# A change to a kernel

A Trainium2 kernel in Tile. Each change is traced through the code before it is run; then its result is given, and at the end why.

## The inputs

From the reference program:

~~~python
D_MODEL = 1024
BATCH = 1
SEQ = 256
DEPTH = 2
SGU_CHUNK = 128
SGU_GROUPS = 4
SGU_WIDTH = 512
SGU_GROUP_W = SGU_WIDTH // SGU_GROUPS
SSM_WIDTH = 512
SSM_GROUP = 16
SSM_GROUPS = SSM_WIDTH // SSM_GROUP
SSM_STATE = 64
DT_MIN = 0.001
DT_MAX = 0.1
ATT_HEADS = 8
HEAD_DIM = 64
ATT_WIDTH = ATT_HEADS * HEAD_DIM
MOBA_BLOCK = 256
MOBA_TOPK = 3
Q_CHUNK = 128
N_BRANCH = 3
IN_COLS = 2 * SGU_WIDTH + SSM_WIDTH + 3 * ATT_WIDTH + N_BRANCH * D_MODEL
D_FF = -(-8 * D_MODEL // (3 * 256)) * 256
DN_ALPHA = (2 * DEPTH) ** 0.25
DN_BETA = (8 * DEPTH) ** -0.25
LN_EPS = 1e-5
NEG_INF = -1e30
DEPTH_2 = 1
CTX_LEN = 256
GRID_W = 64
H_M = 8
D_HM = 64
W_M = H_M * D_HM
H_R = 8
D_HR = 64
W_R = H_R * D_HR
MIX_W = W_M + W_R
W_LORA = 64
A_LORA = 64
G_LORA = 128
CONV_K = 3
CONV_CH = 2 * W_M + 3 * W_R
SECTION_WIDTHS = (W_M, W_M, W_R, W_R, W_R, W_M, W_M, 4 * H_M, W_LORA, W_LORA, A_LORA, G_LORA)
IN_COLS_2 = sum(SECTION_WIDTHS)
CHUNK = 64
N_GROUPS = 4
E_PER_GROUP = 8
def setup_inputs(seed=0):
    out = dict(first_inputs(seed))
    for name, value in second_inputs(seed + 1).items():
        if name != "x":
            out[name + "_2"] = value
    return out
def setup_inputs(seed=0):
    import zlib
    import numpy as np
    out = dict(_drawn_inputs(seed))
    spreads = {}
    factors = {'sgu_ln_g': 5.478,
     'sgu_ln_b': 7.02,
     'sgu_b': 4.491,
     'ssm_lambda_re': 64.0,
     'ssm_lambda_im': 28.896,
     'ssm_log_dt': 27.24,
     'ssm_b_re': 37.44,
     'ssm_b_im': 35.856,
     'ssm_c_re': 23.56,
     'ssm_c_im': 30.296,
     'glu_b': 25.149,
     'm_bias_i_2': 3.523,
     'm_norm_w_2': 3.095,
     'r_kk_2': 35.754,
     'r_ka_2': 3.331,
     'r_norm_w_2': 3.056,
     'r_norm_b_2': 14.485,
     'ln2_b_2': 2.823,
     'rt_g_b_2': 4.578,
     'rt_e_b_2': 12.711}
    for name, (base, spread) in spreads.items():
        noise = np.random.default_rng([zlib.crc32(name.encode()), seed]).standard_normal(out[name].shape)
        drawn = base * np.exp(spread * noise) if base else spread * noise
        out[name] = jnp.asarray(drawn.astype(out[name].dtype))
    for name, factor in factors.items():
        out[name] = (out[name] * factor).astype(out[name].dtype)
    return out
~~~

## The kernel

This version passes the check below. Parts that the changes do not touch are left out, as marked.

~~~python
import math
from contextlib import ExitStack, contextmanager
import concourse.bass as bass
import concourse.tile as tile
from concourse import mybir
from concourse._compat import with_exitstack
F32 = mybir.dt.float32
F32R = mybir.dt.float32r
BF16 = mybir.dt.bfloat16
I32 = mybir.dt.int32
AF = mybir.ActivationFunctionType
# ... lines 12 to 17 stand in the diff
RSQRT_MAGIC = float(0x5F3759DF)
GELU_C = math.sqrt(2.0 / math.pi)
def bc(ap, n):
    return ap.unsqueeze(len(ap.shape)).to_broadcast(list(ap.shape) + [n])
def f32(ap):
    return ap.bitcast(F32)
class Kern:
    def __init__(self, ctx, tc):
# ... lines 26 to 28 left out
        self.sp = ctx.enter_context(tc.tile_pool(name="small", bufs=2, reuse_waits="tile"))
# ... lines 30 to 44 left out
    def raws(self, n):
        self.n += 1
        with self.tc.tile_pool(name=f"raw{self.n}", bufs=1, reuse_waits="tile") as self.wp:
# ... lines 48 to 50 left out
    def parts(self, n):
        self.n += 1
        with self.tc.tile_pool(name=f"parts{self.n}", bufs=1, reuse_waits="tile") as self.hp:
# ... lines 54 to 56 left out
    def banks(self, **n):
        self.n += 1
        with self.tc.tile_pool(name=f"psum{self.n}", bufs=1, space=bass.MemoryType.PSUM, reuse_waits="tile") as self.pp:
# ... lines 60 to 68 left out
    def step(self, gen, tags, rate):
        old, self.tags = self.tags, tags
        alive = all([next(gen, self) is not self for _ in range(rate)])
# ... lines 72 to 75 left out
    def run(self, gen):
        for _ in gen:
            self.tick()
    def finish(self, gen):
        for o in self.others:
            if o[0] is gen:
                while self.step(*o):
                    pass
        self.others = [o for o in self.others if o[0] is not gen]
    def mm(self, out, lhsT, rhs, start=True, stop=True):
# ... lines 86 to 94 left out
    def ts(self, out, a, s1, op0, s2=None, op1=None):
        if op1 is None:
            self.nc.vector.tensor_scalar(out=out, in0=a, scalar1=s1, scalar2=None, op0=op0)
        else:
            self.nc.vector.tensor_scalar(out=out, in0=a, scalar1=s1, scalar2=s2, op0=op0, op1=op1)
# ... lines 100 to 103 left out
    def split(self, hi, lo, src, scale=None):
        if scale is None:
# ... lines 106 to 115 left out
        raw = self.wp.tile([P, a, b], F32, tag="raw", name=f"raw{self.n}", bufs=self.RAW)
# ... lines 117 to 122 left out
            hi.append(self.hp.tile([P, g, b], F32R, tag="whi", name=f"whi{self.n}_{i}", bufs=2 * self.HL))
# ... lines 124 to 129 left out
    def mm3(self, out, lh, ll, rh, rl, start, stop):
        self.mm(out, lh, rh, start=start, stop=False)
        self.mm(out, lh, rl, start=False, stop=False)
        self.mm(out, ll, rh, start=False, stop=stop)
    def proj_T(self, w, x, evac, tag="acc"):
# ... lines 135 to 153 left out
    def proj_N(self, w, x, evac, tag="acc"):
# ... lines 155 to 157 left out
        for c in range(N // 512):
            ps = [self.psum(tag=tag) for _ in range(2)]
            for kh in range(kc):
                hi, lo = self.load_w(w[kh * 512:(kh + 1) * 512, c * 512:(c + 1) * 512]
                                     .rearrange("(k p) c -> p k c", p=P), 4, 512)
                for k in range(4):
                    kk = kh * 4 + k
                    for h in range(2):
                        ts_ = slice(h * P, h * P + P)
                        o = ps[h]
                        ah, al = self.col(xh, kk)[:, ts_], self.col(xl, kk)[:, ts_]
                        self.mm(o, ah, hi(k), start=kk == 0, stop=False)
                        self.mm(o, ah, lo(k), start=False, stop=False)
                        self.mm(o, al, hi(k), start=False, stop=kk == kc * 4 - 1)
# ... lines 172 to 188 left out
        at, starts = 0, []
# ... lines 190 to 202 left out
    def ln_stats(self, x, width, eps, name):
# ... lines 204 to 210 left out
        rs = self.sp.tile([P, 2], F32, tag="ln_rs", name=f"rs_{name}")
# ... lines 212 to 214 left out
        for i in range(3):
            self.stt(t, y, a, y, ALU.mult, ALU.mult)
            self.stt(y if i < 2 else rs[:, 0:1], t, 1.5, y, ALU.add, ALU.mult)
        self.stt(rs[:, 1:2], mv[:, 0:1], -1.0, rs[:, 0:1], ALU.mult, ALU.mult)
        return mv, rs
    def bcast_row(self, out, row):
        self.nc.sync.dma_start(out, row.unsqueeze(0).to_broadcast([P, row.shape[0]]))
# ... lines 222 to 230 left out
class Residual:
    def __init__(self, kk, x_old, alpha, name, xp):
        self.kk, self.x_old, self.alpha, self.name, self.xp = kk, x_old, alpha, name, xp
        self.x = x_old
    def add(self, h, c, ps):
        s = slice(c * 512, (c + 1) * 512)
        self.kk.stt(self.x[:, h, s], self.x_old[:, h, s], self.alpha, ps, ALU.mult, ALU.add)
# ... lines 238 to 241 left out
    def norm(self, eps):
        kk = self.kk
        self.xn = self.xp.tile([P, 2, D], F32, tag="xn", name=f"xn_{self.name}", bufs=1)
        for h in range(2):
            _, rs = kk.ln_stats(self.x[:, h], D, eps, f"{self.name}{h}")
            kk.act(self.xn[:, h], self.x[:, h], AF.Identity, scale=rs[:, 0:1], bias=rs[:, 1:2])
        return self.xn
    def affine(self):
        kk = self.kk
# ... lines 251 to 254 left out
def to_T(kk, xn, gT, bT, name, xp):
# ... lines 256 to 258 left out
    for b in range(4):
# ... lines 260 to 266 left out
        if gT is None:
# ... lines 268 to 274 left out
class Block1:
# ... lines 276 to 280 left out
    EPS = 1e-5
    def __init__(self, kk, a, xp, half):
        self.kk, self.a, self.xp, self.half = kk, a, xp, half
# ... lines 284 to 287 left out
        nd_i = kk.wp.tile([P, 384], I32, tag="raw", name="nd_i", bufs=kk.RAW)
# ... lines 289 to 292 left out
        for at, n, base in ((0, P, 0), (P, T, P)):
# ... lines 294 to 308 left out
        nc.vector.tensor_reduce(out=self.odd[:, 1:2], in_=b16[:, 0:4], axis=AX.X, op=ALU.add)
        kk.ts(self.odd[:, 0:1], self.odd[:, 1:2], -1.0, ALU.mult, 1.0, ALU.add)
    def load(self, l, dma):
        kk, a, sp = self.kk, self.a, self.xp
        raw = sp.tile([96, P], F32, tag="s5raw", name=f"s5raw{l}", bufs=1)
# ... lines 314 to 319 left out
        for i, n in enumerate(("ssm_b_re", "ssm_b_im")):
# ... lines 321 to 323 left out
        for i, n in enumerate(("ssm_c_re", "ssm_c_im")):
            dma(cc[:, i], a[n][l].rearrange("(q g) h p -> (g h) q p", q=4))
        self.loaded = (raw, dtr, bb, cc)
    def s5_params(self, l):
        kk, a = self.kk, self.a
        nc, sp = kk.nc, self.mp
        raw, dtr, bb, cc = self.loaded
# ... lines 331 to 337 left out
        dt, th, r, s1, c1, cr, ci, m, t0, t1, are, t2, lre, lim = (w[:, i] for i in range(14))
# ... lines 339 to 354 left out
        kk.act(t0, th, AF.Sin, scale=0.5)
# ... lines 356 to 383 left out
        tmp = sp.tile([P, 16, 8], F32, tag="s5tmp", name=f"s5tmp{l}", bufs=1)
        for tab, n, at in ((small, 4, 1), (big, 3, 5)):
            nc.vector.memset(tab[:, 0, :, 0:1], 1.0)
            nc.vector.memset(tab[:, 1, :, 0:1], 0.0)
            for i in range(n):
# ... lines 389 to 391 left out
                C2, S2, tm = tab[:, 0, :, v:2 * v], tab[:, 1, :, v:2 * v], tmp[:, :, 0:v]
# ... lines 393 to 429 left out
    def s5_quartet(self, l, q, pr, u, y, dcol):
        kk = self.kk
# ... lines 432 to 473 left out
        bg = [bc(pr["big"][:, i, j4], 16) for i in range(2)]
        kk.tt(v4(cos), bg[0], sm[0])
        kk.tt(v4(t0), bg[1], sm[1])
        kk.tt(cos, cos, t0, ALU.subtract)
        yield
        kk.tt(v4(sin), bg[0], sm[1])
        kk.tt(v4(t0), bg[1], sm[0])
# ... lines 481 to 512 left out
        for j in range(4):
            s = slice(32 * j, 32 * j + 32)
            for i, h in enumerate((hr, hi)):
# ... lines 516 to 523 left out
        kk = self.kk
        th = self.a4("th", (P, 8, T), tag="th", bufs=1)
        return th, kk.proj_T(w, xT, lambda m, ps: kk.act(th[:, m], ps, AF.Tanh, scale=0.5))
    def branch(self, w, th, br, merged, first):
        kk = self.kk
# ... lines 529 to 534 left out
        kk.run(kk.proj_T(w, br, ev))
    def br_tiles(self, n):
        return (self.a4(f"brh{n}", dt=F32R, tag="brh", bufs=1), self.a4(f"brl{n}", dt=F32R, tag="brl", bufs=1))
    def attention(self, l, qT, kz, v, br):
        kk = self.kk
        nc, sp = kk.nc, self.mp
        for b in range(4):
# ... lines 542 to 544 left out
            for i in range(2):
# ... lines 546 to 550 left out
                for hf, s in ((0, slice(0, P)), (1, slice(P, 384))):
                    c = 2 * i + hf
                    nc.vector.tensor_reduce(out=st[:, 0, c:c + 1], in_=sc[:, i, s], axis=AX.X, op=ALU.max)
# ... lines 554 to 578 left out
    def sgu(self, l, u, v, br):
        kk, a = self.kk, self.a
# ... lines 581 to 583 left out
        bs, wT = (cs[:, i].rearrange("p (g t) -> p g t", g=4) for i in (2, 3))
        kk.bcast_row(g, a["sgu_ln_g"][l])
        kk.bcast_row(b, a["sgu_ln_b"][l])
        kk.gp(bs, a["sgu_b"][l].unsqueeze(0).to_broadcast([P, 4, P]))
# ... lines 588 to 593 left out
        for n in range(2):
            _, rs = kk.ln_stats(v[:, n], 512, self.EPS, f"sgu{l}{n}")
            kk.ts(v[:, n], v[:, n], rs[:, 0:1], ALU.mult, rs[:, 1:2], ALU.add)
# ... lines 597 to 599 left out
        for i in range(2):
# ... lines 601 to 606 left out
            kk.tt(m, ps.rearrange("p (g n t) -> p g n t", g=2, n=2),
                  bs[:, 2 * i:2 * i + 2].unsqueeze(2).to_broadcast([P, 2, 2, P]), ALU.add)
# ... lines 609 to 612 left out
    def s5(self, l, pr, u, y, vec, at_d):
        kk = self.kk
        for q in range(4):
            yield from self.s5_quartet(l, q, pr, u[:, q], y[:, q], vec[:, at_d + q:at_d + q + 1])
# ... lines 617 to 619 left out
        kk, a = self.kk, self.a
# ... lines 621 to 631 left out
    BG = {"mm": "bg", "acc": "bg", "pu": "bg"}
    def vectors(self, l):
        a = self.a
        return self.kk.vec_load([a[n][l] for n in ("ln1_g", "ln1_b", "ln2_g", "ln2_b", "ssm_d", "glu_b")], f"b1_{l}")
    def mixer(self, l, xT, vec, at):
        kk, a, xp = self.kk, self.a, self.xp
        nc = kk.nc
        w_in = a["w_in"][l]
        with kk.tc.tile_pool(name=f"mix{l}", bufs=1, reuse_waits="tile") as mp:
# ... lines 641 to 643 left out
            kk.run(kk.proj_T(w_in[:, 1024:1536], xT, lambda m, ps: nc.scalar.copy(
# ... lines 645 to 648 left out
            kk.run(kk.proj_T(w_in[:, 1536:2048], xT, lambda m, ps: kk.act(qT[:, m], ps, AF.Copy, scale=0.125)))
# ... lines 650 to 653 left out
            kk.run(kk.proj_T(w_in[:, 2048:2560], xT, ev_k))
            v = self.a4("v", (P, 2, 512))
            kk.run(kk.proj_N(w_in[:, 2560:3072], xT, lambda h, c, ps: nc.scalar.copy(v[:, h], ps)))
# ... lines 657 to 659 left out
            kk.run(g)
# ... lines 661 to 664 left out
            kk.run(kk.proj_T(w_in[:, 0:512], xT, lambda m, ps: kk.gelu(u[:, m], ps, [P, T], mp)))
            vs = self.a4("sv", (P, 2, 512))
            kk.run(kk.proj_N(w_in[:, 512:1024], xT, lambda h, c, ps: kk.gelu(vs[:, h], ps, [P, 512], mp)))
# ... lines 668 to 670 left out
            kk.run(g)
# ... lines 672 to 678 left out
            kk.run(self.glu(l, y, br, vec, at[5]))
            kk.run(g)
# ... lines 681 to 686 left out
    def rest(self, l, x, mix, vec, at, beside, rate):
        kk, a, xp = self.kk, self.a, self.xp
        with kk.tc.tile_pool(name=f"ffn{l}", bufs=1, reuse_waits="tile") as fp:
# ... lines 690 to 692 left out
            kk.run(kk.proj_N(a["w_out"][l], mix, res.add))
# ... lines 694 to 704 left out
    def ffn(self, l, xT, old, res, fp):
        kk, a = self.kk, self.a
        w1, w3, w2 = a["ffn_w1"][l], a["ffn_w3"][l], a["ffn_w2"][l]
        xh, xl = xT
        acc = [[kk.psum(tag="acc") for _ in range(2)] for _ in range(2)]
# ... lines 710 to 729 left out
        def down(c, hh, hl):
            hi, lo = kk.load_w(w2[c * 256:(c + 1) * 256].rearrange("(k p) c -> p k c", p=P), 2, 1024)
            for k in range(2):
                for h in range(2):
                    ts_ = slice(h * P, h * P + P)
                    for c2 in range(2):
                        o = acc[h][c2]
# ... lines 737 to 750 left out
class Block2:
# ... lines 752 to 755 left out
    EPS = 1e-6
# ... lines 757 to 762 left out
    def __init__(self, kk, a, half):
        self.kk, self.a, self.half = kk, a, half
        self.dp = kk.ctx.enter_context(kk.tc.tile_pool(name="dram", bufs=1, space=bass.MemoryType.DRAM))
        cp = kk.cp
        self.have = set()
# ... lines 768 to 773 left out
    def consts(self):
        kk, a = self.kk, self.a
# ... lines 776 to 794 left out
        nc.vector.tensor_reduce(out=self.eye16, in_=kk.ident.rearrange("p (b j) -> p j b", j=16), axis=AX.X, op=ALU.add)
# ... lines 796 to 799 left out
        for d in range(2):
            t = cp.tile([P, 2, 64], F32, name=f"mt{d}_{v}")
# ... lines 802 to 828 left out
    def gate_consts(self):
        kk, a = self.kk, self.a
# ... lines 831 to 842 left out
        for d in range(2):
            for j, n in enumerate(("m_bias_i_2", "m_bias_f_2")):
                nc.sync.dma_start(self.gbias[32 * d:32 * d + 8, j:j + 1], a[n][0, d].unsqueeze(1))
    def t_(self, pool, name, shape, dt=F32, tag=None, bufs=1):
        self.kk.n += 1
        return pool.tile(list(shape), dt, tag=tag or name, name=f"{name}{self.kk.n}", bufs=bufs)
    def ada(self, j0, j1):
        kk, a, cp = self.kk, self.a, self.kk.cp
        nc = kk.nc
        w, b = a["w_ada_2"][0], a["b_ada_2"][0]
        with kk.tc.tile_pool(name=f"ada{j0}", bufs=1, reuse_waits="tile") as ap, kk.const(ap):
# ... lines 854 to 869 left out
            for j in range(j0, j1):
                s, h = j // 2, j % 2
                ps = kk.psum(tag="acc")
                for kh in range(2):
                    kk.n += 1
                    raw = kk.wp.tile([P, 4, 512], F32, tag="raw", name=f"raw{kk.n}", bufs=kk.RAW)
# ... lines 876 to 882 left out
                tmp = self.t_(ap, "ada_tmp", [P, 512])
                nc.scalar.copy(tmp, ps)
                if s not in (2, 5):
                    ps = kk.psum()
                    for q in range(4):
                        kk.tr(ps[:, q * P:(q + 1) * P], tmp[:, q * P:(q + 1) * P])
                    nc.vector.tensor_reduce(
                        out=self.modT[:, s, 4 * h:4 * h + 4],
                        in_=ps.rearrange("p (q g r) -> p q r g", q=4, g=4)[:, :, 0:2], axis=AX.X, op=ALU.add)
# ... lines 892 to 898 stand in the diff
                yield
            for s in range(j0 // 2, j1 // 2):
                if s not in (2, 5):
                    i = 8 * s - 4 * j0
                    kk.stt(self.modT[:, s], self.modT[:, s], 1.0 if s in (1, 4) else 0.0, bc(bT[:, i:i + 8], 2),
                           ALU.add, ALU.add)
    def mod_cols(self, which, pool):
# ... lines 906 to 909 left out
    def taps_load(self):
        kk = self.kk
# ... lines 912 to 914 left out
        return [kk.vec_load([w], f"cw{i}_{kk.n}") for i, w in enumerate((cw[0:n0], cw[n0:9 * self.CONV_CH]))]
# ... lines 916 to 922 left out
        kk, a = self.kk, self.a
# ... lines 924 to 927 left out
    def small_done(self, loaded, lat):
        kk, a = self.kk, self.a
# ... lines 930 to 934 left out
        if lat:
            self.gB = self.t_(kk.cp, "gB", [P, 512])
            nc.sync.dma_start(self.gB, a["r_gB_2"][0])
        v, at = kk.vec_done(loaded)
        self.v = {n: v[:, s:s + 4] for n, s in zip(("w00", "w01", "a0", "kk", "ka", "bonus", "gw", "gb", "mw"), at)}
        sc = self.t_(kk.cp, "rsc", [P, 5, 4])
        for j, n in enumerate(("w00", "w01", "a0")):
# ... lines 942 to 947 left out
    def conv(self, out, src, blk, grid):
        kk = self.kk
        R, W = (4, 64) if grid else (1, 256)
        o = out.rearrange("p (r w) -> p r w", r=R)
        s = src.rearrange("p (r w) -> p r w", r=R)
        kk.act(out, src, AF.Copy, scale=self.tap(1, 1, blk))
        for i in range(3) if grid else (1,):
            for j in range(3):
# ... lines 956 to 959 left out
                c0, c1 = max(0, -dj), W - max(0, dj)
                kk.stt(o[:, r0:r1, c0:c1], s[:, r0 + di:r1 + di, c0 + dj:c1 + dj], self.tap(i, j, blk),
                       o[:, r0:r1, c0:c1], ALU.mult, ALU.add)
    def conv_proj(self, out, w, xT, blk0, grid, pool, then=None):
        kk = self.kk
        def ev(m, ps):
            t = self.t_(pool, "cv_in", [P, T], bufs=3)
            kk.nc.scalar.copy(t, ps)
            o = out[:, m] if then is None else self.t_(pool, "cv_out", [P, T], bufs=2)
            self.conv(o, t, blk0 + m, grid)
            if then is not None:
                then(m, o)
        yield from kk.proj_T(w, xT, ev)
    def silu(self, x, scale, pool):
        kk = self.kk
        t = self.t_(pool, "silu_t", [P, T], bufs=2)
        kk.act(t, x, AF.Tanh, scale=0.5)
        kk.stt(t, t, 1.0, x, ALU.add, ALU.mult)
        kk.act(t, t, AF.Copy, scale=0.5 * scale)
        return t
    def tail(self, seg, xT, pool, mp, lat):
        kk, a = self.kk, self.a
# ... lines 982 to 984 left out
        nw = 4 if lat else 3
        banks = [kk.psum(tag="acc") for _ in range(2)]
        ps = [banks[i // 2][:, (i % 2) * T:(i % 2) * T + T] for i in range(nw)]
# ... lines 988 to 1002 left out
        if lat:
# ... lines 1004 to 1016 left out
        kk.act(t, t, AF.Exp, scale=-1.0)
        kk.act(t, t, AF.Ln, bias=1.0)
# ... lines 1019 to 1031 left out
        kk = self.kk
        ps = kk.psum()
        for h in range(2):
            kk.tr(ps[:, h * 64:h * 64 + 64], rows[:, h * P:(h + 1) * P])
        t = self.t_(pool, name, [P, 2, 64])
        kk.nc.vector.tensor_copy(t, ps[:, 0:P].rearrange("p (h r) -> p h r", h=2))
        return t
    def v_aug(self, v, w, xT):
        kk = self.kk
# ... lines 1041 to 1047 stand in the diff
        kha = self.t_(pool, "rw_kha", [P, 4, T])
        kmod = self.t_(pool, "rw_kmod", [P, 4, T])
        ss = kk.psum()
        for b in range(4):
            kap = self.t_(tp, "rw_kap", [P, T], tag="lw")
# ... lines 1053 to 1061 stand in the diff
            kk.stt(t_, t_, -0.5, a_, ALU.mult, ALU.mult)
            kk.stt(r_, t_, 1.5, r_, ALU.add, ALU.mult)
        for b in range(4):
            ps = kk.psum()
            kk.mm(ps[:, 0:T], self.hselT[:, b], r_)
            kk.mm(ps[:, T:2 * T], self.aB[:, b * P:(b + 1) * P], seg["la"])
            av = self.t_(tp, "rw_a", [P, T], tag="cum")
            kk.act(av, ps[:, T:2 * T], AF.Tanh, scale=0.5, bias=self.v["a0h"][:, b:b + 1])
            kk.ts(av, av, 0.5, ALU.mult, 0.5, ALU.add)
            km = self.t_(tp, "rw_km", [P, T], tag="ef")
            kk.ts(km, av, self.v["ka"][:, b:b + 1], ALU.mult, self.v["1-ka"][:, b:b + 1], ALU.add)
            kk.tt(kmod[:, b], km, rk[:, b])
            kk.stt(rk[:, b], rk[:, b], self.v["-kk"][:, b:b + 1], ps[:, 0:T], ALU.mult, ALU.mult)
            kk.stt(kha[:, b], rk[:, b], -1.0, av, ALU.mult, ALU.mult)
            yield
        seg["kha"], seg["kmod"] = kha, kmod
        vz = self.t_(pool, "rw_vz", [P, 4, 4, P])
        for b in range(4):
            ps = kk.psum()
            for h in range(2):
                kk.tr(ps[:, h * P:(h + 1) * P], seg["rv"][:, b, h * P:(h + 1) * P])
            for c in range(4):
                o = 64 * (c % 2)
                nc.scalar.copy(vz[64:128, b, c], ps[o:o + 64, (c // 2) * P:(c // 2 + 1) * P])
            yield
        seg["vz"] = vz
    def lanes(self, work):
        kk, i = self.kk, 0
        while work:
# ... lines 1091 to 1103 stand in the diff
        work, n = [], len(bs)
        N16 = t("N16", [P, n, 4, 16])
        R16 = t("R16", [P, n, 4, 16])
        c4 = lambda x: x.rearrange("p (c t) -> p c t", c=4)
        for bi, b in enumerate(bs):
            ps = kk.psum()
            kk.mm(ps[:, 0:T], self.wB[64 * d:64 * d + 64, b * P:(b + 1) * P], seg["tw"][64 * d:64 * d + 64])
            lw = short("lw", [P, T])
            kk.act(lw, ps[:, 0:T], AF.Tanh, scale=0.5, bias=self.v[f"w0{d}h"][:, b:b + 1])
            kk.ts(lw, lw, -0.5 * self.DECAY, ALU.mult, -0.5 * self.DECAY, ALU.add)
            c = short("cum", [P, T])
            rv = (lambda x: x) if d == 0 else (lambda x: x[:, ::-1])
            nc.vector.tensor_tensor_scan(out=rv(c), data0=rv(self.reset[d]), data1=rv(lw), initial=0.0,
                                         op0=ALU.mult, op1=ALU.add)
            kk.tt(lw, c, lw, ALU.subtract)
            kk.act(lw, lw, AF.Exp)
            ef = short("ef", [P, T])
            kk.tt(c4(ef), c4(c)[:, :, end:end + 1].to_broadcast([P, 4, 64]), c4(c), ALU.subtract)
# ... lines 1122 to 1128 stand in the diff
            rl = None
            if lat:
                ep = short("ep", [P, T], "lw")
                kk.act(ep, c, AF.Exp)
                rl = t("RL", [P, 4, 2, 64], n)
                kk.tt(ep, seg["rr"][:, b], ep)
                for h in range(2):
                    kk.act(rl[:, :, h], c4(ep), AF.Copy, scale=self.half[:, h:h + 1])
# ... lines 1137 to 1139 left out
            for j, key in enumerate(("kha", "kmod")):
                kk.tt(bk[:, :, j], c4(seg[key][:, b]), c4(c))
                kk.tt(bt[:, :, j], c4(seg[key][:, b]), c4(ef))
            btT = t("BTT", [P, 4, P], n)
# ... lines 1144 to 1147 left out
            mt = t("MT", [P, 4, 2, P] if lat else [P, 4, 2, 64], n)
            msk = self.mt_mask[d]
            for q in range(2):
                ps = kk.psum()
                w = P if lat else 64
                pv = ps[:, 0:4 * w].rearrange("p (c h t) -> p c h t", c=2, h=2)
                for c_ in range(2):
                    lhs = bk[:, 2 * q + c_].rearrange("p a b -> p (a b)")
                    kk.mm(pv[:, c_, :, 0:64], lhs, al[:, 2 * q + c_])
                    if lat:
                        kk.mm(pv[:, c_, :, 64:128], lhs, rl[:, 2 * q + c_])
                mv = mt[:, 2 * q:2 * q + 2].rearrange("p c h t -> p (c h) t")
                kk.tt(mv, ps[:, 0:4 * w].rearrange("p (x t) -> p x t", x=4),
                      msk.rearrange("p a b -> p (a b)")[:, 0:w].unsqueeze(1).to_broadcast([P, 4, w]))
            lt = t("LT", [P, 4, 64], n)
            for h in range(2):
                nc.vector.tensor_copy(lt[64 * h:64 * h + 64], mt[0:64, :, h, 0:64])
            n16 = short("n16t", [P, 4, 4, 16], "lw")
            kk.tt(n16, lt.rearrange("p c (b j) -> p c b j", j=16),
                  self.bm4.unsqueeze(1).unsqueeze(3).to_broadcast([P, 4, 4, 16]))
            nc.vector.tensor_reduce(out=N16[:, bi], in_=n16.rearrange("p c b j -> p c j b"), axis=AX.X, op=ALU.add)
            work.append((b, al, rl, btT, mt, lt, pc))
            yield
        Rv = R16.rearrange("p b c j -> p (b c) j")
        Nv = N16.rearrange("p b c j -> p (b c) j")
        nc.vector.tensor_copy(Rv, self.eye16.unsqueeze(1).to_broadcast([P, 4 * n, 16]))
        for i in (range(15, 0, -1) if d == 0 else range(0, 15)):
            j = slice(i, 16) if d == 0 else slice(0, i + 1)
            B = t("Bsh", [P, 4 * n, 16])[:, :, j]
            nc.vector.stream_shuffle(out=B, in_=Rv[:, :, j], mask=[i] * 16 + [16 + i] * 16)
            kk.tt(B, B, Nv[:, :, i:i + 1].to_broadcast(list(B.shape)))
# ... lines 1179 to 1187 stand in the diff
        S = self.S[d][:, b]
        t = lambda name, shape, tag=None: self.t_(pool, name, shape, tag=tag)
        flat = lambda x: x.rearrange("p c t -> p (c t)")
        C = range(4)
        def four(f):
            ps = kk.psum()
            for c in C:
                f(c, ps[:, c * P:(c + 1) * P])
            return ps
        RB = t("RB", [P, 4, P])
        kk.tt(RB.rearrange("p c (b j) -> p c b j", j=16), R16.unsqueeze(2).to_broadcast([P, 4, 8, 16]),
              self.bd16.rearrange("p (b j) -> p b j", j=16).unsqueeze(1).to_broadcast([P, 4, 8, 16]))
        LB = []
        for m in (self.m32, self.m64):
            LB.append(t("LB", [P, 4, P]))
            kk.tt(LB[-1].rearrange("p c (h t) -> p c h t", h=2), lt.unsqueeze(2).to_broadcast([P, 4, 2, 64]),
                  m.rearrange("p (h t) -> p h t", h=2).unsqueeze(1).to_broadcast([P, 4, 2, 64]))
        T16 = t("T16", [P, 4, P])
        ps = four(lambda c, o: kk.tr(o, RB[:, c]))
        nc.scalar.copy(flat(T16), ps)
        X = t("X", [P, 4, P])
        ps = four(lambda c, o: kk.mm(o, LB[0][:, c], T16[:, c]))
        nc.scalar.copy(flat(X), ps)
        ps = four(lambda c, o: kk.mm(o, X[:, c], RB[:, c]))
        kk.tt(flat(RB), flat(RB), ps, ALU.add)
        yield
        T16 = t("T16", [P, 4, P])
        ps = four(lambda c, o: kk.tr(o, RB[:, c]))
        nc.scalar.copy(flat(T16), ps)
        X2 = t("X", [P, 4, P])
        ps = four(lambda c, o: kk.mm(o, LB[1][:, c], T16[:, c]))
        nc.scalar.copy(flat(X2), ps)
        ps = four(lambda c, o: kk.mm(o, X2[:, c], RB[:, c]))
        kk.tt(flat(RB), flat(RB), ps, ALU.add)
        yield
        AB = t("AB", [P, 4, P], "X")
        ps = four(lambda c, o: kk.tr(o, al[:, c].rearrange("p h t -> p (h t)")))
        nc.scalar.copy(flat(AB), ps)
        GT = t("GT", [P, 4, P], "LB")
        ps = four(lambda c, o: kk.mm(o, AB[:, c], RB[:, c]))
# ... lines 1228 to 1234 stand in the diff
                kk.mm(ps[64 * h:64 * h + 64, c * 64:c * 64 + 64], mt[64:128, c, h, 0:64], vz[64:128, c, 64 * h:64 * h + 64])
        nc.scalar.copy(flat(W), ps[:, 0:256])
# ... lines 1237 to 1243 stand in the diff
        order = list(C if d == 0 else reversed(C))
        SS = t("SS", [P, 4, 64], "T16")
        nc.scalar.copy(SS[:, 0], S)
        st = [SS[:, i] for i in range(4)] + [S]
        for i, c in enumerate(order):
            pu = kk.psum(tag="pu")
            for h in range(2):
                kk.mm(pu[0:64, hs[h]], RB[:, c, hs[h]], W[:, c], start=h == 0, stop=False)
            for h in range(2):
                kk.mm(pu[0:64, hs[h]], GT[:, c, hs[h]], st[i], start=False, stop=h == 1)
            nc.scalar.copy(UV[0:64, c], pu[0:64, 0:P])
            pS = kk.psum(tag="pu")
            for h in range(2):
                kk.mm(pS[hs[h], 0:64], BTT[:, c, hs[h]], UV[:, c, hs[h]])
            kk.stt(st[i + 1], st[i], pc[:, c:c + 1], pS[:, 0:64], ALU.mult, ALU.add)
            yield
        if y is not None:
            py = kk.psum(tag="py")
            for i, c in enumerate(order):
                o = 64 * (c % 2)
                for h in range(2):
                    yo = py[o:o + 64, (c // 2) * P + 64 * h:(c // 2) * P + 64 * h + 64]
                    kk.mm(yo, rl[:, c, h], st[i], start=True, stop=False)
                    kk.mm(yo, mt[:, c, h, 64:128], UV[:, c, hs[h]], start=False, stop=True)
            yb = y[:, :, b * P:(b + 1) * P]
            pv = py[:, 0:T].rearrange("p (f e) -> p f e", f=2)
# ... lines 1270 to 1274 left out
    def headnorm(self, x, eps, pool):
        kk = self.kk
        nc = kk.nc
        for hf in range(2):
            xv = x[:, hf].rearrange("p (h d) -> p h d", d=64)
            st = self.t_(pool, "hn_st", [P, 3, 8], bufs=2)
            nc.vector.tensor_reduce(out=st[:, 0], in_=xv, axis=AX.X, op=ALU.add)
# ... lines 1282 to 1285 left out
            nc.vector.tensor_reduce(out=st[:, 1], in_=sq.rearrange("p (h d) -> p h d", d=64), axis=AX.X, op=ALU.add)
# ... lines 1287 to 1289 left out
    def context(self):
        kk, a = self.kk, self.a
# ... lines 1292 to 1296 left out
        with kk.tc.tile_pool(name="ctx_m", bufs=1, reuse_waits="tile") as mp:
# ... lines 1298 to 1302 left out
            for h in range(2):
                _, rs = kk.ln_stats(x[:, h], D, self.EPS, f"ctx{h}")
                kk.ts(x[:, h], x[:, h], rs[:, 0:1], ALU.mult, rs[:, 1:2], ALU.add)
            yield from self.ada(0, 4)
# ... lines 1307 to 1312 left out
            yield from self.tail(seg, xT, mp, mp, False)
# ... lines 1314 to 1320 left out
            yield from self.conv_proj(None, w[:, 512:1024], xT, 4, False, mp, ev_k)
            yield from self.conv_proj(seg["rk"], w[:, 1536:2048], xT, 12, False, mp)
            yield from self.conv_proj(seg["rv"], w[:, 2048:2560], xT, 16, False, mp)
# ... lines 1324 to 1326 left out
            yield from self.v_aug(va, w[:, 2560:3072], xT)
            A = self.t_(mp, "c_A", [64, 3])
            nc.vector.tensor_reduce(out=A[:, 0:1], in_=seg["a"], axis=AX.X, op=ALU.max)
# ... lines 1330 to 1355 left out
    def context_rw(self, d):
        kk, a = self.kk, self.a
        nc = kk.nc
        with kk.tc.tile_pool(name="ctx_r", bufs=1, reuse_waits="tile") as rp:
            small = self.small_load()
            seg = {}
            for n, w in self.wait.items():
                seg[n] = self.t_(rp, f"c_{n}", [P, 4, T] if n[0] == "r" else list(w.shape))
                nc.sync.dma_start(seg[n].rearrange("p a t -> p (a t)") if n[0] == "r" else seg[n], w)
            self.consts()
# ... lines 1366 to 1374 stand in the diff
        rows = self.t_(pool, "ml_rows", [P, 3, T])
        nc.vector.memset(rows[64:128], 0.0)
        M, lint, em = (rows[0:64, i] for i in range(3))
        av, b = seg["a"], seg["b"]
        self.scan(M, av, av, self.mctx, ALU.max, ALU.max)
        kk.tt(em, b, M, ALU.add)
        kk.act(em, em, AF.Exp, scale=-1.0)
# ... lines 1382 to 1385 left out
        for bp in range(4):
# ... lines 1387 to 1392 left out
            for d in range(2):
# ... lines 1394 to 1406 left out
                for i in range(2):
# ... lines 1408 to 1426 left out
                    for th in range(2):
                        use = [s for s in (0, 1) if rng[s][0] <= th * P < rng[s][1]]
                        for n, s in enumerate(use):
# ... lines 1430 to 1447 left out
    def lat_in(self, x, seg, mix, mp, pool):
        kk, a = self.kk, self.a
# ... lines 1450 to 1453 left out
        for h in range(2):
            _, rs = kk.ln_stats(x[:, h], D, self.EPS, f"lat{h}")
            kk.ts(xn[:, h], x[:, h], rs[:, 0:1], ALU.mult, rs[:, 1:2], ALU.add)
        scale, shift = self.mod_cols(0, mp)
        xT = to_T(kk, xn, scale, shift, "lat", mp)
        kk.run(self.tail(seg, xT, pool, mp, True))
# ... lines 1460 to 1462 left out
        kk.run(self.conv_proj(None, w[:, 0:512], xT, 0, True, mp, ev_q))
# ... lines 1464 to 1468 left out
        kk.run(self.conv_proj(None, w[:, 512:1024], xT, 4, True, mp, ev_k))
        va = t("l_va", [P, 2, self.H, 65])
        kk.run(self.v_aug(va, w[:, 2560:3072], xT))
        hm = t("l_hm", [P, 2, 512])
        ml = kk.beside(self.mlstm(seg, qT, kz, va, hm, mp), {"qk": "bg", "po": "mm"}, 3)
        kk.run(self.conv_proj(seg["rk"], w[:, 1536:2048], xT, 12, True, mp))
        kk.run(self.conv_proj(seg["rv"], w[:, 2048:2560], xT, 16, True, mp))
        kk.run(self.conv_proj(seg["rr"], w[:, 1024:1536], xT, 8, True, mp))
# ... lines 1477 to 1480 left out
        kk.run(kk.proj_T(w[:, 3072:3584], xT, ev_mo))
# ... lines 1482 to 1490 left out
    def mixer(self, x):
        kk, a = self.kk, self.a
        nc = kk.nc
        with kk.tc.tile_pool(name="lat", bufs=1, reuse_waits="tile") as pool:
            seg = {}
            y = self.t_(pool, "l_y", [P, 2, 512])
            for n in ("rk", "rv", "rr"):
                seg[n] = self.t_(pool, f"l_{n}", [P, 4, T])
            mix = [self.t_(pool, f"mix_m{i}", [P, 4, T], F32R) for i in range(2)]
            with kk.raws(3), kk.parts(2), kk.tc.tile_pool(name="lat_m", bufs=1, reuse_waits="tile", side="right") as mp:
                self.lat_in(x, seg, mix, mp, pool)
            with kk.raws(2):
# ... lines 1503 to 1512 stand in the diff
                        ps = kk.psum()
# ... lines 1514 to 1522 stand in the diff
                kk.bcast_row(g1, self.rows[2])
                self.headnorm(y, self.GN_EPS, op)
                mr = [self.t_(op, f"mix_r{i}", [P, 4, T], F32R) for i in range(2)]
                for b in range(4):
                    ps = kk.psum()
                    for h in range(2):
                        kk.tr(ps[:, h * P:(h + 1) * P], y[:, h, b * P:(b + 1) * P])
# ... lines 1530 to 1542 left out
                kk.run(kk.proj_N(a["w_out_2"][0], ([mix[0], mr[0]], [mix[1], mr[1]]), ev))
                res.norm(self.EPS)
                res.affine()
    def route(self, x, mp):
        kk, a = self.kk, self.a
# ... lines 1548 to 1558 left out
        with kk.tc.tile_pool(name="route", bufs=1, reuse_waits="tile") as pool:
# ... lines 1560 to 1566 left out
            row = t("r_row", [P, P + 1])
            nc.vector.tensor_copy(row, io_i[:, T:T + P + 1])
            pid = row[:, P:P + 1]
# ... lines 1570 to 1596 left out
            rs = []
            for h in range(2):
# ... lines 1599 to 1604 left out
                rs.append(kk.ln_stats(x[:, h], D, self.EPS, f"moe{h}")[1])
            for h in range(2):
                kk.act(xn[:, h], x[:, h], AF.Identity, scale=rs[h][:, 0:1], bias=rs[h][:, 1:2])
# ... lines 1608 to 1614 left out
            for h in range(2):
                kk.tr(ps[:, h * 64:h * 64 + 36], lgT[:, h * P:(h + 1) * P])
                kk.stt(lg[:, h], rsum, rs[h][:, 1:2], rb, ALU.mult, ALU.add)
            for h in range(2):
                kk.stt(lg[:, h], ps[:, h * 64:h * 64 + 36], rs[h][:, 0:1], lg[:, h], ALU.mult, ALU.add)
# ... lines 1620 to 1681 left out
            tmp = t("r_tmp", [P, 2, 2, 32])
            kk.tt(tmp, oh, rk[:, 0:2].unsqueeze(2).to_broadcast([P, 2, 2, 32]))
            nc.vector.tensor_reduce(out=sr[:, 0].rearrange("p (h k) -> p h k", h=2), in_=tmp, axis=AX.X, op=ALU.add)
            for i, n in ((1, 2), (2, 3)):
                kk.tt(tmp.rearrange("p h k e -> p (h k) e"), oh.rearrange("p h k e -> p (h k) e"),
                      nb[:, n:n + 1].to_broadcast([P, 4, 32]))
                nc.vector.tensor_reduce(out=sr[:, i].rearrange("p (h k) -> p h k", h=2), in_=tmp, axis=AX.X,
# ... lines 1689 to 1703 left out
            self.X = {}
# ... lines 1705 to 1724 left out
            for n in range(4):
                ohr, ohs = t("r_ohr", [P, P], bufs=2), t("r_ohs", [P, NT], bufs=2)
                kk.ts(ohr, row[:, 0:P], rank[:, n:n + 1], ALU.is_equal)
# ... lines 1728 to 1732 left out
        kk = self.kk
# ... lines 1734 to 1738 left out
        kk, a = self.kk, self.a
# ... lines 1740 to 1753 left out
        kk = self.kk
# ... lines 1755 to 1759 left out
    def next_w(self, w):
        kk = self.kk
        if not self.ahead:
            return kk.load_w(*w)
        raw, a, b = self.ahead.pop(0)
        if self.later:
            n = self.later.pop(0)
# ... lines 1767 to 1771 left out
    def gather(self, j, mp, sp, n=4):
        kk = self.kk
        t = lambda name, shape, dt=F32, bufs=1: self.t_(mp, name, shape, dt, bufs=bufs)
        at = t("m_at", [P, 4])
# ... lines 1776 to 1781 left out
        X = self.t_(sp, f"m_X{n}", [P, KD, n, 2, 64], F32R, bufs=min(n, 2))
        for k in range(KD):
            ps = kk.psum(tag="bg" if n > 1 or k % 2 else "mm")
            for i, xp in enumerate((self.xh, self.xl)):
# ... lines 1786 to 1789 left out
            if n == 1 and k % 2:
                kk.nc.vector.tensor_copy(X[:, k], pv[:, 0:n])
            else:
                kk.nc.scalar.copy(X[:, k], pv[:, 0:n])
            yield
        for i in range(n):
            self.X[j + i] = X[:, :, i]
    def slot_up(self, j, mp, X, between):
        kk = self.kk
        w = self.chunks(j)
        G = self.t_(mp, "m_G", [P, 2, 512])
        for n in range(2):
            ps = kk.psum()
            for q in range(2):
                hi, lo = self.next_w(next(w))
                for k in range(4):
                    d = 4 * q + k
                    xb = X[:, d].rearrange("p i r -> p (i r)")
                    if d < KD - 1:
                        kk.mm(ps, xb, hi(k), start=d == 0, stop=False)
                    kk.mm(ps[0:64], X[:, d, 0], lo(k), start=False, stop=False)
# ... lines 1811 to 1815 left out
    def slot_hidden(self, mp, G):
        kk = self.kk
        t = lambda name, shape, dt=F32, bufs=1: self.t_(mp, name, shape, dt, bufs=bufs)
        ps = kk.psum(tag="bg")
# ... lines 1820 to 1832 left out
        kk = self.kk
# ... lines 1834 to 1851 left out
    def slot_add(self, j, mp, Y, acc, start, stop):
        kk = self.kk
# ... lines 1854 to 1858 left out
        for h in range(2):
            for c in range(2):
                kk.mm(acc[2 * h + c], o[:, h * P:(h + 1) * P], Y[:, c * 512:(c + 1) * 512], start=start, stop=stop)
            yield
    def slots(self, j0, j1, mp, x):
        kk = self.kk
        acc = [kk.psum(tag="acc") for _ in range(4)]
# ... lines 1866 to 1872 left out
        for j in range(j0, j1 + 2):
            up, down, add = j < j1, j0 <= j - 1 < j1, j0 <= j - 2
            adds = self.slot_add(j - 2, mp, Y.pop(j - 2), acc, j - 2 == j0, j - 1 == j1) if add else iter(())
            if up:
                G, w[j] = self.slot_up(j, mp, self.X.pop(j), lambda n: next(adds, None))
# ... lines 1878 to 1884 left out
            for i, _ in enumerate(more):
# ... lines 1886 to 1889 left out
            if down:
                Y[j - 1] = self.slot_down(j - 1, mp, H.pop(j - 1), w.pop(j - 1))
            if up:
                H[j] = self.slot_hidden(mp, G)
        for h in range(2):
            for c in range(2):
                s = slice(c * 512, (c + 1) * 512)
                f = self.t_(mp, "m_G", [P, 2, 512])[:, 0]
                kk.tt(f, acc[2 * h + c], self.g2[:, s])
                kk.tt(x[:, h, s], x[:, h, s], f, ALU.add)
    def moe(self, x, out):
        kk, a = self.kk, self.a
        nc = kk.nc
        with kk.tc.tile_pool(name="moe", bufs=1, reuse_waits="tile") as mp:
            self.mp = mp
            self.route(x, mp)
            with kk.tc.tile_pool(name="slots", bufs=1, reuse_waits="tile") as sp:
# ... lines 1907 to 1918 left out
                for h in range(2):
                    y = x[:, h]
                    _, rs = kk.ln_stats(y, D, self.EPS, f"fin{h}")
                    kk.act(y, y, AF.Identity, scale=rs[:, 0:1], bias=rs[:, 1:2])
# ... lines 1923 to 1926 left out
def two_blocks_kernel(ctx, tc, *args):
    nc = tc.nc
    a, out = dict(zip(_INS, args)), args[-1]
    kk = Kern(ctx, tc)
# ... lines 1931 to 1939 left out
    early.enter_context(kk.banks(acc=4, mm=2, bg=2))
    kk.ep = early.enter_context(tc.tile_pool(name="early", bufs=1, reuse_waits="tile", side="right"))
    with kk.const(p2):
        b2 = Block2(kk, a, half)
    def beside(d):
        if d == 0:
            with tc.tile_pool(name="ctx_a", bufs=1, reuse_waits="tile") as cp, kk.const(cp):
                yield from b2.context()
        with tc.tile_pool(name="ctx_b", bufs=1, reuse_waits="tile") as cp, kk.const(cp):
            yield from b2.context_rw(d)
    with tc.tile_pool(name="one", bufs=1, reuse_waits="tile") as p1, kk.const(p1), kk.raws(3), kk.parts(2):
# ... lines 1951 to 1961 left out
    with tc.tile_pool(name="mixer", bufs=1, reuse_waits="tile") as p3, kk.const(p3):
# ... lines 1963 to 1968 left out
    with kk.raws(7), kk.parts(3), kk.banks(acc=4, mm=4):
        kk.tags = {"bg": "mm"}
# ... lines 1971 to 1979 left out
def kernel(**inputs):
# ... lines 1981 to 1983 left out
    from concourse import mybir as _mybir
    from concourse.bass_utils import run_bass_kernel_spmd as _run
# ... lines 1986 to 1991 left out
    for i, (shape, dtype) in enumerate(_OUTS):
# ... lines 1993 to 1998 left out
~~~

## The check

Each version is built for the chip and then run in the instruction-level simulator with its race detector on. The run must end, and the outputs must be finite and agree with the reference within bounds. A version can fail by a data race, a semaphore race, a deadlock, NaN or inf, wrong values, a read of memory that it has not written, or a refusal by the build. The simulator fills memory that was never written with NaN and refuses most reads of bytes that still belong to an earlier tile. Tile gives a tile its slot at its first write; tiles of one tag take their slots in the order in which the code first writes them, while other ready work may be reordered; a deadlock over slots is found when the kernel is built.

## Change 1, to the kernel above

~~~diff
--- before.py
+++ after.py
@@ -12,6 +12,7 @@
 ALU = mybir.AluOpType
 AX = mybir.AxisListType
 P = 128
+NP = 5
 T = 256
 D = 1024
 KD = D // P
@@ -892,7 +893,7 @@
                 if s >= 2:
                     ps = kk.psum()
                     kk.mm(ps[0:32], sel, tmp)
-                    row = self.t_(ap, "ada_row", [1, 512])
+                    row = self.t_(ap, "ada_row", [1, 512], tag="ada_tmp")
                     kk.gp(row, b[j * 512:(j + 1) * 512].unsqueeze(0))
                     kk.stt(row, ps[0:1], 1.0 if s == 4 else 0.0, row, ALU.add, ALU.add)
                     kk.gp(self.rows[s:s + 1, h * 512:(h + 1) * 512], row)
@@ -1041,7 +1042,7 @@
         kk.nc.vector.memset(v[:, :, :, 64:65], 1.0)
         yield from kk.proj_N(
             w, xT, lambda h, c, ps: kk.nc.scalar.copy(v[:, h, :, 0:64], ps.rearrange("p (h d) -> p h d", d=64)))
-    def rw_shared(self, seg, pool, tp):
+    def rw_shared(self, seg, pool, tp, tp2):
         kk = self.kk
         nc = kk.nc
         rk = seg["rk"]
@@ -1053,9 +1054,8 @@
             kk.act(kap, rk[:, b], AF.Square, scale=self.v["kk"][:, b:b + 1])
             kk.mm(ss[0:8, 0:T], self.hsel[:, b], kap, start=b == 0, stop=b == 3)
         yield
-        rs = self.t_(tp, "rw_rs", [8, 3, T], tag="rw_rs")
-        kk.ts(rs[:, 0], ss[0:8, 0:T], 1e-24, ALU.max)
-        r_, a_, t_ = rs[:, 1], rs[:, 0], rs[:, 2]
+        r_, a_, t_ = (self.t_(tp2, f"rw_{n}", [8, T], tag=n) for n in ("ef", "cum", "lw"))
+        kk.ts(a_, ss[0:8, 0:T], 1e-24, ALU.max)
         kk.ts(r_.bitcast(I32), a_.bitcast(I32), -0.5, ALU.mult, RSQRT_MAGIC, ALU.add)
         for _ in range(3):
             kk.tt(t_, r_, r_)
@@ -1091,13 +1091,31 @@
             work = [w for w in work if w[2] > i or kk.step(w[0], w[1], 1)]
             i += 1
             yield
-    def rw_lane(self, seg, jobs, pool, tmp, y=None):
-        for d, bs in jobs:
-            yield from self.rw_job(seg, d, bs, pool, tmp, y)
-    def rw_job(self, seg, d, bs, pool, tmp, y):
+    def rw_pipe(self, seg, preps, tmps, pools, y, banks):
+        ready, done = {}, set()
+        n = len(preps)
+        def before(p):
+            for j in range(p, 8, 2):
+                while j >= n and j - n not in done:
+                    yield
+                ready[j] = yield from self.rw_prep(seg, j % 2, (j // 2,), preps[j % n], tmps[p], True)
+        def after(i):
+            for j in (i, i + 4):
+                while j not in ready:
+                    yield
+                work, R16 = ready.pop(j)
+                yield from self.rw_pair(seg, j % 2, work[0][0], pools[i], preps[j % n], *work[0][1:], R16[:, 0], y, 1)
+                done.add(j)
+        tags = lambda b: {t: b for t in ("mm", "pu", "py")}
+        return self.lanes([(before(p), tags(banks[p]), 5 * p) for p in range(2)] +
+                          [(after(i), tags(banks[2 + i]), 0) for i in range(4)])
+    def rw_job(self, seg, d, bs, pool):
+        work, R16 = yield from self.rw_prep(seg, d, bs, pool, pool, False)
+        for i, x in enumerate(work):
+            yield from self.rw_pair(seg, d, x[0], pool, pool, *x[1:], R16[:, i], None, len(bs))
+    def rw_prep(self, seg, d, bs, pool, tmp, lat):
         kk = self.kk
         nc = kk.nc
-        lat = y is not None
         end = 63 if d == 0 else 0
         t = lambda name, shape, bufs=1: self.t_(pool, name, shape, bufs=bufs)
         short = lambda name, shape, tag=None: self.t_(tmp, name, shape, tag=tag)
@@ -1122,7 +1140,7 @@
             kk.act(ef, ef, AF.Exp)
             pc = t("PC", [P, 4], n)
             kk.act(pc, c4(c)[:, :, end], AF.Exp)
-            al = t("AL", [P, 4, 2, 64], n)
+            al = t("AL", [P, 4, P], n).rearrange("p c (h t) -> p c h t", h=2)
             kk.tt(lw, seg["rk"][:, b], lw)
             for h in range(2):
                 kk.act(al[:, :, h], c4(lw), AF.Copy, scale=self.half[:, h:h + 1])
@@ -1179,9 +1197,8 @@
             kk.tt(Rv[:, :, j], Rv[:, :, j], B, ALU.add)
             if i % 3 == 0:
                 yield
-        for i, x in enumerate(work):
-            yield from self.rw_pair(seg, d, x[0], pool, *x[1:], R16[:, i], y)
-    def rw_pair(self, seg, d, b, pool, al, rl, BTT, mt, lt, pc, R16, y):
+        return work, R16
+    def rw_pair(self, seg, d, b, pool, prep, al, rl, BTT, mt, lt, pc, R16, y, n):
         kk = self.kk
         nc = kk.nc
         lat = y is not None
@@ -1228,7 +1245,7 @@
         nc.scalar.copy(flat(GT), ps)
         yield
         vz = seg["vz"][:, b]
-        W = t("W", [P, 4, 64])
+        W = self.t_(prep, "W", [P, 4, 64], tag="LT", bufs=n)
         ps = kk.psum()
         for c in C:
             for h in range(2):
@@ -1237,7 +1254,7 @@
         if d == 0 and lat:
             UV = vz
         else:
-            UV = t("UV", [P, 4, P])
+            UV = self.t_(prep, "UV", [P, 4, P], tag="AL", bufs=n)
             nc.scalar.copy(UV[64:128], vz[64:128])
         yield
         hs = [slice(64 * h, 64 * h + 64) for h in range(2)]
@@ -1366,9 +1383,10 @@
             for _ in range(6):
                 yield
             self.small_done(small, False)
-            yield from self.rw_shared(seg, rp, rp)
+            yield from self.rw_shared(seg, rp, rp, rp)
             nc.vector.memset(self.S[d], 0.0)
-            yield from self.rw_lane(seg, [(d, (0, 1)), (d, (2, 3))], rp, rp)
+            for bs in ((0, 1), (2, 3)):
+                yield from self.rw_job(seg, d, bs, rp)
     def mlstm(self, seg, qT, kz, va, hm, pool):
         kk = self.kk
         nc = kk.nc
@@ -1503,10 +1521,11 @@
                 with ExitStack() as st:
                     pool_ = lambda n: st.enter_context(kk.tc.tile_pool(name=n, bufs=1, reuse_waits="tile"))
                     rp, tmps, pools = pool_("lat_r"), [pool_(f"lat_s{i}") for i in range(2)], [pool_(f"lat_{i}") for i in range(4)]
+                    preps = [pool_(f"lat_p{i}") for i in range(NP)]
                     ada = kk.beside(self.ada(4, 12), {"acc": "bg", "mm": "bg"})
                     old, kk.tags = kk.tags, {"mm": "acc"}
                     p0 = tmps[0]
-                    kk.run(self.rw_shared(seg, rp, p0))
+                    kk.run(self.rw_shared(seg, rp, p0, tmps[1]))
                     for b in range(4):
                         t = self.t_(p0, "bo_t", [P, T], tag="lw")
                         kk.stt(t, seg["rr"][:, b], self.v["bonus"][:, b:b + 1], seg["kmod"][:, b], ALU.mult, ALU.mult)
@@ -1514,9 +1533,7 @@
                         kk.mm(ps[:, 0:T], self.bd64, t)
                         kk.tt(seg["rv"][:, b], seg["rv"][:, b], ps[:, 0:T])
                     kk.tags = old
-                    kk.run(self.lanes([(self.rw_lane(seg, [(i % 2, (i // 2,)), (i % 2, (i // 2 + 2,))], pools[i], tmps[i // 2], y),
-                                        {t: ("acc", "acc", "mm", "bg")[i] for t in ("mm", "pu", "py")}, 5 * i)
-                                       for i in range(4)]))
+                    kk.run(self.rw_pipe(seg, preps, tmps, pools, y, ("bg", "bg", "acc", "acc", "acc", "mm")))
                     kk.finish(ada)
             with kk.tc.tile_pool(name="lat_o", bufs=1, reuse_waits="tile") as op, kk.raws(4), kk.parts(2):
                 g1 = self.t_(op, "g1", [P, D])
~~~

### Trace

1. Hunks in order.
- `NP = 5` is a new constant.
- `ada`: `ada_row` [1,512] moves into tag `ada_tmp` of pool `ap`, bufs=1.
- `rw_shared`: gains `tp2`. The [8,3,T] tile `rw_rs` becomes three [8,T] tiles `r_`, `a_`, `t_` with tags `ef`, `cum`, `lw` in `tp2`.
- `rw_lane` is replaced by `rw_pipe`, with two preparing and four consuming generators. The preparing part of `rw_job` moves out into `rw_prep`, and `rw_pair` now also takes the prep pool.
- `AL` is allocated as [P,4,P] and viewed as [P,4,2,64].
- `W` goes to tag `LT` and `UV` to tag `AL`, both in the prep pool with bufs=n.
- `context_rw`: calls `rw_shared(seg, rp, rp, rp)`, then two `rw_job`s.
- `mixer`: adds five pools `lat_p{i}`, calls `rw_shared(seg, rp, p0, tmps[1])`, and runs `rw_pipe` with six bank tags.

2. `ada_row`. Is `tmp` still needed once `row` is first written? Its readers are the transposes (for s not in (2,5)) and `kk.mm(ps[0:32], sel, tmp)`, all issued before `kk.gp(row, ...)`. `row` is last read by the store to `self.rows`. The next j's `tmp` takes the slot after that. The chain is linear: tmp, row, tmp. The operands keep their partitions (`ps[0:1]` and row partition 0), so nothing changes there.

3. `rw_shared` in the mixer. `kap`, `av` and `km` use tags lw, cum and ef of `p0`, while `r_`, `a_` and `t_` use ef, cum and lw of `tmps[1]`. The pools are distinct, so `r_` keeps its slot through all four `kk.mm(ps[:, 0:T], self.hselT[:, b], r_)`. Afterwards `rw_prep` for p=1 takes those tags, once r_, a_ and t_ have had their last reads. Closed by `tp2` being another pool.

4. `rw_shared` in the context. Here pool = tp = tp2 = `rp`, and `t_` defaults to bufs=1. In code order the first writes by tag are:
- lw: kap0, kap1, kap2, kap3, t_
- cum: a_, av0, av1, av2, av3
- ef: r_, km0, km1, km2, km3

The lw chain: kap3's last reader is the `hsel` matmul, issued before t_ is written. Fine.
The cum chain: a_ is last read in the third Newton step, before av0. Fine.
The ef chain: is `r_` dead when km0 is first written? Its readers include `kk.mm(ps[:, 0:T], self.hselT[:, b], r_)` for b = 0, 1, 2 and 3. km0 is written inside b=0, by `kk.ts(km, av, ...)`. So km0 waits for the matmul of b=3.

5. Can the matmul of b=3 run ahead of km0? It needs hselT and r_, both available, plus a PSUM tile of its own from `ps = kk.psum()`. Consider the life of ps0. Its last reader is `kk.stt(rk[:, b], rk[:, b], ..., ps[:, 0:T], ...)` of b=0. That instruction overwrites rk[:,0], which `kk.tt(kmod[:, b], km, rk[:, b])` must read first, and that tt needs km0. So ps0 is not released before km0 is written. Likewise ps1 waits on km1, which follows km0 in tag ef. The b=3 matmul therefore needs four banks of its tag held at once (ps0, ps1, ps2, ps3).

6. How many banks does the tag have? The early phase opens `kk.banks(acc=4, mm=2, bg=2)`. A default `psum()` is remapped through `self.tags`. The `beside` call that passes the tags for the context stands in lines left out. With either mm or bg there are two banks. Only acc would give four, and Block1's own `acc` allocations, such as the four accumulators of `ffn`, use that tag. Two of the printed maps for work beside other work send mm to bg: `BG = {"mm": "bg", ...}`, and `{"acc": "bg", "mm": "bg"}` for ada.

With two banks:
- ps0 and ps1 fill the tag.
- ps2 waits for ps0, so for stt0, kmod0 and km0.
- km0 waits for r_ to be released, which needs mm3.
- mm3 needs ps3, which comes after ps2.

That is a closed cycle. Reordering does not break it, because every edge is a data dependency or a slot. The earlier code kept r_ in its own tag `rw_rs`, so that edge did not exist.

7. Could the bank be freed another way? `av` reads ps[:, T:2*T], but ps0 is one tile, and its release needs all its accessors, the stt included. No. PSUM has 8 banks of 2 KiB, as the Trainium skill's PSUM page says, and 4+2+2 uses them all, so no spare one exists.

8. `AL` view. [P,4,P] and [P,4,2,64] are the same 2 KiB. The later `al[:, c].rearrange("p h t -> p (h t)")` merges contiguous dims. Legal.

9. `W` in tag LT. lt is read by both `LB` builds, before W's copy. With n=1 the order is lt, W. In the context n=2 gives lt0, lt1, W0, W1. W0 takes lt0's slot once pair 0's LB builds are done, and W1 has a free slot after pair 1's builds at the latest. No cycle. `UV` in tag AL: al's last reader is the transpose into `AB`, before UV. Both halves are written before they are read: 64:128 by the copy from vz, 0:64[c] by the copy from pu, before the `BTT` matmul. That matmul contracts over all 128 partitions of column c only, so it is covered.

10. `rw_pipe` by hand. before(0) makes j=0, 2, 4, 6; before(1) makes 1, 3, 5, 7; after(i) takes i and i+4. Prep slots are j%5: 0, 1, 2, 3, 4, 0, 1, 2. j=5 waits for done 0, j=6 for done 1, j=7 for done 2. Jobs 0 to 2 depend on no later job, so the generators end. The direction is j%2 and b is j//2, giving all eight pairs once. `work[0][1:]` is six values, matching al..pc, then R16, y and n=1. `yield from` returns the `return work, R16` pair.

11. Order of y between directions. The code after `pv = py...` is left out, so which direction stores first and which adds is not visible. For d=0 `UV = vz` writes vz[0:64], while d=1 reads only vz[64:128]. No overlap.

12. Space: five prep pools move tiles out of the four lane pools. The full total of `lat` cannot be formed from the printed lines.

13. Weighing. The cycle of step 6 is in the context's `rw_shared`, which is issued ahead of the mixer. It holds on every schedule if the context runs on a two-bank tag, and the build's slot search would report it. The remaining doubt is the hidden tag map and the unseen space total. The forecast is a deadlock over slot `ef` against the PSUM banks.

Verdict before the run: it deadlocks (chance of passing: 7 in 100).

### Result

The version deadlocked.

~~~text
DeadlockException: Deadlock detected!
Tile R16659_5956 (needed by I-6110, InstTensorCopy from kernel.py::1191) is waiting for a slot of tag 'R16' of pool 'ctx_r' (bufs=1); all of that tag's slots are held by R16530_5148.
Tile rw_km508_4978 (needed by I-4979, InstTensorScalarPtr from kernel.py::100) is waiting for a slot of tag 'ef' of pool 'ctx_r' (bufs=1); all of that tag's slots are held by rw_ef503_4958.
Tile bg_512_4994 (needed by I-4995, InstMatmult from kernel.py::87) is waiting for a slot of tag 'bg' of pool 'psum1' (bufs=2); all of that tag's slots are held by bg_506_4972, bg_509_4983.
Tile rw_a510_4986 (needed by I-4987, InstActivation from kernel.py::102) is waiting for a slot of tag 'cum' of pool 'ctx_r' (bufs=1); all of that tag's slots are held by rw_a507_4975.
Tile acc_842_7557 (needed by I-7569, InstMatmult from kernel.py::87) is waiting for a slot of tag 'acc' of pool 'psum1' (bufs=4); all of that tag's slots are held by acc_815_7270, acc_816_7271, acc_823_7394, acc_824_7395.
Tile whi859_0_7726 (needed by I-7728, InstTensorCopy from kernel.py::107) is waiting for a slot of tag 'whi' of pool 'parts3' (bufs=4); all of that tag's slots are held by whi845_0_7561, whi845_1_7565, whi851_0_7651, whi851_1_7655.
Tile raw880_7887 (needed by I-7888, InstDMACopy from kernel.py::118) is waiting for a slot of tag 'raw' of pool 'raw2' (bufs=3); all of that tag's slots are held by raw858_7724, raw860_7761, raw872_7810.
If the tiles on a line above must be live at the same time, raise bufs= for their tag or give some of them another tag.
  line 2012, in kernel: with _tile.TileContext(nc) as tc:
~~~

## Trying a fix

Steps 4 to 6 found this cycle. `rw_km508_4978` waits for tag `ef` of `ctx_r`, held by `rw_ef503_4958`, which is `r_`; `bg_506` and `bg_509` fill the two `bg` banks, so `bg_512` waits. `r_` needs a tag idle throughout that loop: `lw`.

~~~diff
--- before.py
+++ after.py
@@ -1055,5 +1055,5 @@
             kk.mm(ss[0:8, 0:T], self.hsel[:, b], kap, start=b == 0, stop=b == 3)
         yield
-        r_, a_, t_ = (self.t_(tp2, f"rw_{n}", [8, T], tag=n) for n in ("ef", "cum", "lw"))
+        r_, a_, t_ = (self.t_(tp2, f"rw_{n}", [8, T], tag=n) for n in ("lw", "cum", "ef"))
         kk.ts(a_, ss[0:8, 0:T], 1e-24, ALU.max)
         kk.ts(r_.bitcast(I32), a_.bitcast(I32), -0.5, ALU.mult, RSQRT_MAGIC, ALU.add)
~~~

In `ctx_r`, `lw` has its next tile only after all four `hselT` matmuls, while `t_` in `ef` and `a_` in `cum` are dead before `km` and `av` take their slots. The last `kap` is read before `r_` is written. No tile or byte is added. Left open are the space total of the five `lat_p` pools and the order of the two directions' writes to `y`, both resting on left-out lines. Chance of passing: 80 in 100.

The patched version passed the check.

The run confirms that `r_` in `lw` opens the ring, and that no second fault hid behind it; the patched version was not run on a chip. The patch cures the fault for the check and keeps every part of the change. The next `lw` tile, in `ctx_r` and in `tmps[1]`, now waits for the last read of `r_`, where it waited for that of `t_` before. The forecast's two open points, space and `y`, passed. No other printed place needs the same mend.

## Why change 1 failed

The rule comes from the message and the code: a slot returns only after its tile's last reader, so a one-slot tag cannot carry a value past a tile that must be written before that reader can issue. Before the change, all three values lay in `rw_rs`, a tag that nothing else in `ctx_r` took, so neither `km` nor `av` ever waited for their slot.

On a chip. The build stops while the instructions are being ordered, so no program exists and nothing reaches a chip.

The trace in hindsight. The forecast before the first run was right, and steps 4 to 6 decided it. Step 6 left the hidden tag map open between `mm` and `bg`; the message settles it as `bg` with bufs=2, and shows b=2 already blocked, as the step said. Step 11 left open which direction stores `y` first, and step 12 the space for five more pools. The patched version keeps both and passes, which settles them for the simulator and the build. Steps 2, 8, 9 and 10 concern lines that the patched version also keeps. In step 3 `r_` and `t_` now trade tags, but its argument from two distinct pools still holds.

To carry over. When a value read by every trip of a loop is moved into a one-slot tag that the loop body also writes, check whether its last read can issue before the first such write, counting the PSUM banks that the trips between must hold. Do this for each call site, since a helper's two pool arguments may be the same pool at one of them.
